# A change to a kernel

A Trainium2 kernel in raw Bass. Each change is traced through the code before it is run; then its result is given, and at the end why.

## The inputs

From the reference program:

~~~python
D_MODEL = 1024
BATCH = 1
SEQ = 256
DEPTH = 2
CTX_LEN = 256
GRID_W = 64
N_EVEN = (DEPTH + 1) // 2
N_ODD = DEPTH // 2
EPS = 1e-6
CONV_W = 3
SSD_HEADS = 8
SSD_HEAD_DIM = 64
SSD_INNER = SSD_HEADS * SSD_HEAD_DIM
SSD_GROUPS = 2
SSD_STATE = 64
SSD_CHUNK = 128
SSD_CONV_DIM = SSD_INNER + 2 * SSD_GROUPS * SSD_STATE
ATT_Q_HEADS = 8
ATT_KV_HEADS = 2
ATT_HEAD_DIM = 64
ATT_BLOCK = 128
WINDOW = 128
ROPE_THETA = 10000.0
ML_HEADS = 8
ML_QK_DIM = 64
ML_V_DIM = 128
ML_CHUNK = 128
ML_INNER = ML_HEADS * ML_V_DIM
ML_QKV = 2 * ML_HEADS * ML_QK_DIM + ML_INNER
N_EXPERTS = 16
N_GROUPS = 4
TOPK_GROUP = 1
TOP_K = 2
D_EXPERT = 512
EVEN_SIZES = (SSD_INNER, SSD_CONV_DIM, 2 * SSD_HEADS, ATT_Q_HEADS * ATT_HEAD_DIM, ATT_KV_HEADS * ATT_HEAD_DIM, ATT_KV_HEADS * ATT_HEAD_DIM)
EVEN_IN = sum(EVEN_SIZES)
EVEN_MIX = SSD_INNER + ATT_Q_HEADS * ATT_HEAD_DIM
ODD_SIZES = (ML_QKV, ML_INNER, 2 * ML_HEADS, 2 * ML_HEADS)
ODD_IN = sum(ODD_SIZES)
~~~

The reference program's inputs, by name, type and shape:

~~~text
x: float32 [1, 256, 1024]
c: float32 [1, 1024]
ctx: float32 [1, 256, 1024]
c_ctx: float32 [1024]
router_w: float32 [1024, 16]
router_b: float32 [16]
norm_mix: float32 [2, 1024]
norm_ffn: float32 [2, 1024]
w_mod: float32 [2, 1024, 6144]
b_mod: float32 [2, 6144]
ev_w_in: float32 [1, 1024, 2064]
ev_conv_w: float32 [1, 3, 768]
ev_conv_b: float32 [1, 768]
ev_dt_bias: float32 [1, 2, 8]
ev_a_log: float32 [1, 2, 8]
ev_d_skip: float32 [1, 8]
ev_ssd_norm: float32 [1, 512]
ev_q_norm: float32 [1, 64]
ev_k_norm: float32 [1, 64]
ev_sink: float32 [1, 8]
ev_w_out: float32 [1, 1024, 1024]
od_w_in: float32 [1, 1024, 3104]
od_conv_w: float32 [1, 3, 2048]
od_conv_b: float32 [1, 2048]
od_igate_b: float32 [1, 2, 8]
od_fgate_b: float32 [1, 2, 8]
od_head_norm: float32 [1, 1024]
od_w_out: float32 [1, 1024, 1024]
moe_w1: float32 [2, 16, 1024, 512]
moe_w3: float32 [2, 16, 1024, 512]
moe_w2: float32 [2, 16, 512, 1024]
~~~

## The kernel

This version passes the check below. Parts that the changes do not touch are left out, as marked.

~~~python
import concourse.bass as bass
from concourse import mybir
from concourse.alu_op_type import AluOpType as ALU
import numpy as np
F32 = mybir.dt.float32
BF16 = mybir.dt.bfloat16
U32 = mybir.dt.uint32
ACT = mybir.ActivationFunctionType
AX = mybir.AxisListType
P = 128
D = 1024
KD = D // P
NT = 4
TOK = NT * P
STREAM = 256
# ... lines 16 to 26 left out
DV = 128
VA = DV + 1
E = 16
FE = 512
KF = FE // P
RMAX = TOK // P
NCOL = RMAX * E
NSLOT = 4
MSLOT = 8
ARENA_SLOTS = range(2, 6)
# ... lines 37 to 41 left out
def hybrid_program(nc, x, c, ctx, c_ctx, router_w, router_b, norm_mix, norm_ffn, w_mod, b_mod,
# ... lines 43 to 47 left out
    def S(name):
        if name not in sems:
            sems[name] = nc.alloc_semaphore(name)
        return sems[name]
# ... lines 52 to 57 left out
    def sb(name, shape, dt=F32):
        return nc.alloc_sbuf_tensor(name, shape, dt)
    ring = sb("ring", [P, NSLOT, 4096])
    xres = sb("xres", [P, NT, D])
    cf = sb("cf", [P, const_f.shape[1]])
    cb = sb("cb", [P, const_b.shape[1]], BF16)
    colsa = sb("colsa", [P, 72])
    colsb = sb("colsb", [P, 64])
    spad = sb("spad", [P, KD, 32])
    bcol = sb("bcol", [P, 4, 2 * MODC])
# ... lines 68 to 74 stand in the diff
    ssdn = sb("ssdn", [P, SSD_IN])
    qkw = sb("qkw", [P, 10, 64])
    hnorm = sb("hnorm", [P, D])
    stat = sb("stat", [P, 64])
# ... lines 79 to 93 stand in the diff
    edesc = cf[:, 144:160]
    tokid = cf[:, 160:164]
# ... lines 96 to 107 stand in the diff
    arena = sb("arena", [P, AREA])
    def view(at, shape, dt=F32):
        n = int(np.prod(shape))
        assert at + n <= AREA, (at + n, AREA)
        v = arena[:, at:at + n]
        names = "abcd"[:len(shape)]
        if len(shape) == 1:
            return v
        return v.rearrange(f"p ({' '.join(names)}) -> p {' '.join(names)}", **dict(zip(names, shape)))
# ... lines 117 to 140 left out
    qT = view(4096, [4, TOK])
    kT2 = view(6144, [2, TOK])
    kdup = view(7168, [NT, 4, 64])
    ptb = [view(16384 + 2048 * i, [4, 2, 2, P]) for i in range(2)]
# ... lines 145 to 154 stand in the diff
    def cols(w, a, b):
        return w[:, a:b].rearrange("(k p) n -> p k n", p=P), (b - a) * KD
# ... lines 157 to 171 left out
    def slot(i, n, k=KD):
        return ring[:, i % NSLOT, 0:k * n].rearrange("p (k n) -> p k n", k=k)
# ... lines 174 to 180 stand in the diff
        if e == 0:
            return int(kind == "w3")
# ... lines 183 to 193 left out
    pe_more, act_more, dve_more, pool_more, sp_more = (counter() for _ in range(5))
    pe, act, dve, pool, sp = nc.tensor, nc.scalar, nc.vector, nc.gpsimd, nc.sync
    def dve_step(ins):
        ins.then_inc(S("dve_step"), 1)
        dve.wait_ge(*dve_more("dve_step"))
    def act_step(ins):
        ins.then_inc(S("act_step"), 1)
        act.wait_ge(*act_more("act_step"))
    def pool_step(ins):
        ins.then_inc(S("pool_step"), 1)
        pool.wait_ge(*pool_more("pool_step"))
# ... lines 205 to 213 left out
    PARAMS = [
# ... lines 215 to 219 left out
    ]
    PARAMS += [
# ... lines 222 to 228 stand in the diff
        (ssdn[:, :], ev_ssd_norm[0].partition_broadcast(P)),
        (qkw[:, 0, :], ev_q_norm[0].partition_broadcast(P)),
        (qkw[:, 8, :], ev_k_norm[0].partition_broadcast(P)),
        (hnorm[:, :], od_head_norm[0].partition_broadcast(P)),
# ... lines 233 to 238 left out
    PARAMS_IN = 16 * len(PARAMS)
    def act_setup():
        act.wait_ge(*act_more("cols_ready"))
        act.activation(stat2[:, 0, 0:16], colsa[:, 32:48], ACT.Exp, scale=-1.0).then_inc(S("c_exp"), 1)
    def act_setup_rest():
        act.wait_ge(S("params"), PARAMS_IN)
        act.activation(rowpar[:, 4:5], rowpar[:, 1:2], ACT.Exp).then_inc(S("c_exp"), 1)
    def pe_setup():
        pe.wait_ge(S("first_params"), 16 * len(FIRST_PARAMS))
        pe.transpose(psum[:, 0, 0:16], rc[0:16, :], ident[0:16, 0:16]).then_inc(S("cols_full"), 1)
    def pe_setup_rest():
        pe.wait_ge(S("params"), PARAMS_IN)
# ... lines 251 to 253 left out
        for b in range(4):
            mm = pe.transpose(psum[:, 5, P + 2 * MODC * b:P + 2 * MODC * (b + 1)], brow[0:2 * MODC, P * b:P * b + P],
                              ident[0:2 * MODC, 0:2 * MODC])
# ... lines 257 to 262 stand in the diff
        dve.wait_ge(*dve_more("cols_ready"))
        dve.wait_ge(*dve_more("c_exp"))
# ... lines 265 to 298 left out
    def act_mod(m):
        act.wait_ge(*act_more("mod_full"))
        if m > 0:
            act.wait_ge(*act_more("modcol_full"))
        act.activation(modrow[:], bank(7), ACT.Copy).then_inc(S("modrow_ready"), 1)
# ... lines 304 to 332 left out
    def act_rstd(n):
        v, y = stat2[:, 0, 0:n], stat2[:, 1, 0:n]
        act.wait_ge(*act_more("var_ready"))
# ... lines 336 to 359 left out
    def act_evac_ht(l, which, tiles, k):
        act.wait_ge(*act_more("ht_full", 1 if k == 0 else 2))
        for dst, src, a, b in ht_halves(l, which, tiles, k):
# ... lines 363 to 397 left out
    def pe_in_even():
        done, at = [], None
        for i, (kind, b, who) in enumerate(IN_EVEN):
# ... lines 401 to 403 left out
            bk = i % 6
            pos = EV0 + {"xbc": b // 4, "dt": 1, "kv": 2, "q": 3, "z": 4}[kind]
            if pos != at:
                weights_here(pos)
                at = pos
# ... lines 409 to 424 left out
        for i, (kind, b, who) in enumerate(IN_EVEN):
# ... lines 426 to 438 left out
    def act_conv():
        for b in range(6):
            act.wait_ge(*act_more("conv_ready"))
            act.activation(xbcT[:, b, :], xbcT[:, b, :], ACT.Silu).then_inc(S("conv_done"), 1)
    def dve_conv(dst, src, wcol, bcol):
        dst = dst.rearrange("p (s n) -> p s n", s=src.shape[1])
# ... lines 445 to 498 left out
    def act_log1p_exp(e):
        act.wait_ge(*act_more("row_dve"))
        act.activation(e, e, ACT.Exp, scale=-1.0).then_inc(S("row_act"), 1)
    def act_log1p_ln(w):
        act.wait_ge(*act_more("row_dve"))
        act.activation(w, w, ACT.Ln).then_inc(S("row_act"), 1)
    def rows(a, q):
# ... lines 506 to 533 left out
    def act_ssd_rows():
# ... lines 535 to 537 left out
        act.wait_ge(*act_more("row_dve"))
# ... lines 539 to 569 left out
    def act_ssd_prepare():
        act.wait_ge(S("qk_normed"), 1)
        for t in range(NT):
            act.wait_ge(*act_more("pre_full"))
            act.activation(xs[:, t, :], bank(t), ACT.Copy).then_inc(S("xs_ready"), 1)
        act.wait_ge(*act_more("pre_full", 6))
        act.activation(eb.rearrange("p s r -> p (s r)"), bank(3, 4 * ROWS), ACT.Copy).then_inc(S("xs_ready"), 1)
# ... lines 577 to 650 left out
    def act_ssd():
        for i in range(8):
            for g in range(2):
                act.wait_ge(*act_more("arg_ready"))
# ... lines 655 to 657 left out
    def dve_ssd():
        for i, (st, d) in enumerate(SSD_ITER):
# ... lines 660 to 665 left out
            if st < 3:
                dve.wait_ge(*dve_more("state_full"))
                for g in range(2):
                    a = slice(64 * g, 64 * g + 64)
                    v = sbd[d][a, 256 * g:256 * g + 256]
                    col = DIR1 * d + 4 * g
# ... lines 672 to 702 left out
    def act_ssd_out():
        for t in range(NT):
            act.wait_ge(*act_more("yz_ready"))
# ... lines 706 to 854 left out
    def act_grow(streams, rows):
        for s in streams:
            for half in range(2):
                act.wait_ge(*act_more("grow_full"))
                act.activation(rows[s][:, 512 * half:512 * half + 512], bank(6 + half), ACT.Copy).then_inc(S("grow_done"), 1)
# ... lines 860 to 923 left out
    def pe_in_odd():
# ... lines 925 to 928 left out
        def transposes(j):
            kind, b = IN_ODD[j]
            pe.wait_ge(S("conv_done"), 6 + j + 1)
            bk = 4 + j % 2
# ... lines 933 to 938 left out
        at = None
        for j, (kind, b) in enumerate(IN_ODD):
            bk = (j + 2) % 4
# ... lines 942 to 946 left out
            if pos != at:
                weights_here(pos)
                at = pos
# ... lines 950 to 971 left out
    def act_in_odd():
        act_log1p_exp(rows(sqo, 2))
        act.wait_ge(*act_more("raw_cleared"))
        act_more("in_full", EVEN_FILLS + 2)
        def silu(j):
            kind, b = IN_ODD[j]
            v = accv[:, j % 4, :] if kind == "v" else (qTo if kind == "q" else kTo)[:, b, :]
            act.wait_ge(*act_more("conv_ready"))
            act.activation(v, v, ACT.Silu).then_inc(S("conv_done"), 1)
        for j, (kind, b) in enumerate(IN_ODD):
# ... lines 982 to 985 left out
            act.wait_ge(*act_more("in_full"))
            if j >= 4:
                act.wait_ge(S("conv_ready"), 6 + j - 3)
            bk = (j + 2) % 4
            if kind == "q":
                act.activation(rawo[:, j % 4, 1, 1:STREAM + 1], bank(bk, STREAM), ACT.Copy).then_inc(S("raw_ready"), 1)
# ... lines 992 to 997 left out
        for n in range(4):
            act.wait_ge(*act_more("in_full"))
            act.activation(og[:, n % 2, 512 * (n // 2):512 * (n // 2) + 512], bank((18 + n) % 4), ACT.Tanh, scale=0.5
                           ).then_inc(S("og_done"), 1)
    def dve_in_odd():
# ... lines 1003 to 1014 left out
        def tok(j):
# ... lines 1016 to 1018 left out
            dst = ktok[:, :, P * b:P * b + P] if kind == "k" else vaug[:, :, b, 0:DV]
            dve.tensor_copy(dst, src).then_inc(S("tok_done"), 1)
        for j, (kind, b) in enumerate(IN_ODD):
# ... lines 1022 to 1043 left out
    def dve_od_rows():
# ... lines 1045 to 1072 left out
        for q in (b, w4, d5):
            last = dve.memset(q[:, 0:STREAM], 0.0)
            dve_step(last) if q is not d5 else last.then_inc(S("row_dve"), 1)
# ... lines 1076 to 1081 left out
    def act_od_rows():
        v, f, b, w4, d5 = (rows(sqo, q) for q in range(5))
        act.wait_ge(*act_more("row_dve"))
# ... lines 1085 to 1087 left out
        act.activation(w4, w4, ACT.Exp, scale=-1.0)
        act.activation(d5, d5, ACT.Exp)
        act.activation(SPA[:, 0:3], SPA[:, 0:3], ACT.Exp).then_inc(S("row_act"), 1)
    def pe_ml_prepare():
# ... lines 1092 to 1102 left out
        for n in range(4):
            t, odd = n // 2, n % 2
# ... lines 1105 to 1189 left out
    def dve_ml():
# ... lines 1191 to 1208 left out
        for i, (st, d) in enumerate(SSD_ITER):
            t = tile_of(st, d)
            if st >= 2:
# ... lines 1212 to 1230 left out
                dst = hacc[:, t - 2, :] if d == first_dir(t) else num
# ... lines 1232 to 1251 left out
    def act_ml():
        for i in range(4):
            for g in range(2):
                act.wait_ge(*act_more("arg_ready"))
# ... lines 1256 to 1275 left out
    def act_ml_out():
        for t in OUT_ORDER:
            act_rstd(H)
            for half in range(2):
                act.wait_ge(*act_more("cat_full"))
                act.activation(catT[:, 4 * half:4 * half + 4, P * (t + 2):P * (t + 3)], bank(2 * t + half).rearrange("p (b n) -> p b n", b=4),
                               ACT.Copy).then_inc(S("cat_act"), 1)
    def rtv(at, shape):
# ... lines 1284 to 1293 stand in the diff
        mm.then_inc(S("score4_full"), 1)
        pe.wait_ge(*pe_more("srow_ready"))
# ... lines 1296 to 1313 left out
            mm = pe.matmul(psum[:, 6, E * NT:E * NT + E], onesb, mk[:, j, :], start=j == 0, stop=j == len(tiles) - 1)
        mm.then_inc(S("pos_full"), 1)
# ... lines 1316 to 1324 stand in the diff
        act.wait_ge(S("modcol_full"), 2 * MODC)
        act.activation(modrow[:, 0:n], bank(4, n), ACT.Copy).then_inc(S("srow_ready"), 1)
        act.wait_ge(*act_more("neg_ready"))
        v = rtv(0, [NT, E])[:, 0:len(tiles), :]
        act.activation(v, v, ACT.Exp, scale=-1.0).then_inc(S("sig_exp"), 1)
        for i, t in enumerate(tiles):
            act.wait_ge(*act_more("back_full"))
            act.activation(htok[:, t, :].rearrange("p (b n) -> p b n", b=2), psum[:, 2 * (i % 2):2 * (i % 2) + 2, :], ACT.Copy
# ... lines 1333 to 1345 stand in the diff
        mx, mn, c23 = (rtv(448 + 32 * j, [NT, 4, 2])[:, 0:n] for j in range(3))
# ... lines 1347 to 1353 stand in the diff
        dve.tensor_reduce(sc, bank(5, P * n).rearrange("p (t g r) -> p t r g", t=n, g=4)[:, :, 0:E, :], AX.X, ALU.add
# ... lines 1355 to 1382 left out
        dve.tensor_tensor(maskb[:, 0:n, :], oh1, oh2, ALU.add).then_inc(S("mask_ready"), 1)
# ... lines 1384 to 1391 stand in the diff
            dve_step(dve.tensor_tensor(t16, pos, oh, ALU.mult))
            dve_step(dve.tensor_reduce(p1[:, :, j:j + 1], t16, AX.X, ALU.add))
            dve.tensor_tensor(slot1[:, j, 0:n, :], bc(iotab.unsqueeze(1), n, P), bc(p1[:, :, j:j + 1], n, P), ALU.is_equal
                              ).then_inc(S("dve_step" if j == 0 else "slot1_ready"), 1)
            if j == 0:
# ... lines 1397 to 1406 stand in the diff
        dve_step(dve.scalar_tensor_tensor(p1, q1, -float(P), p1, ALU.mult, ALU.add))
# ... lines 1408 to 1415 stand in the diff
            dve_step(dve.tensor_reduce(one[:, :, j:j + 1], t16, AX.X, ALU.add))
        dve_step(dve.tensor_tensor(s1, one[:, :, 0:1], one[:, :, 1:2], ALU.add))
        dve_step(dve.reciprocal(s1, s1))
# ... lines 1419 to 1428 stand in the diff
        pool.wait_ge(S("hstored"), 16 * (NT * l + n))
    def pool_table(l, tiles):
# ... lines 1431 to 1444 stand in the diff
    def expert_weights(l, kind, e):
        w, landed, n = home(l, load_of(kind, e))
        pe.wait_ge(landed, n)
# ... lines 1448 to 1463 stand in the diff
    def either(eng, l, e, full, narrow):
        with eng.If(long_list(eng, l, e)):
            full(l, e)
# ... lines 1467 to 1496 stand in the diff
        w = expert_weights(l, "w2", e)
# ... lines 1498 to 1511 left out
    def pe_moe(l):
# ... lines 1513 to 1612 stand in the diff
            sp.wait_ge(*wait)
        sp.dma_start(dst, src).then_inc(S(f"w_ready{pos % NSLOT}"), 16)
# ... lines 1615 to 1618 left out
    EXPERT_USES = [(kind, sem) for kind, sem in (("w1", "h1_full"), ("w3", "h3_full"), ("w2", "y_full"))]
    def used_by_moe(l):
        at = {}
        for e in range(E):
            for kind, sem in EXPERT_USES:
                at[load_of(kind, e)] = (sem, E * l + e + 1)
# ... lines 1625 to 1641 left out
    def sp_before(l):
        if l == 0:
            for dst, src in FIRST_PARAMS:
                sp.dma_start(dst, src).then_inc(S("first_params"), 16)
        srcs, base = (before0, 0) if l == 0 else (before1, OD0)
        for i, (src, _) in enumerate(srcs):
            sp_load(base + i, src, free_wait(base + i))
            if l == 0 and i == 2:
                for dst, src in TOKENS:
                    sp.dma_start(dst, src).then_inc(S("tokens_in"), 16)
            if l == 0 and i == NSLOT - 1:
                sp.wait_ge(S("zeroed"), 1)
                for dst, src in PARAMS:
                    sp.dma_start(dst, src).then_inc(S("params"), 16)
    def sp_moe(l):
        order = sorted((load_of(kind, e), kind, e) for kind in ("w1", "w3", "w2") for e in range(E))
        for i, kind, e in order:
            src = expert_src(l, kind, e)
            dst, landed, _ = home(l, i)
            free = arena_free(l, i) if i % MSLOT in ARENA_SLOTS else free_wait(ring_pos(l, i))
            sp.wait_ge(*free)
            sp.dma_start(dst.rearrange("p (k n) -> p k n", k=src.shape[1]), src).then_inc(landed, 16)
    def extra_rounds(eng, l, tiles, body, ahead=None):
        eng.wait_ge(S("rows_ready"), l + 1)
        longest = eng.value_load(flag[0:1, l:l + 1], min_val=0, max_val=TOK)
# ... lines 1667 to 1673 left out
    def extra(l, name):
        return S(f"extra_{name}{l}")
    XPOS = [MOE_BASE[l] + IN_RING for l in range(2)]
    def sp_extra(l, tiles):
        def ahead():
            sp.wait_ge(S("y_full"), E * (l + 1))
        def body(r, e, n):
            sp.wait_ge(S("rows_ready"), l + 1)
            sp.wait_ge(extra(l, "turn"), n + 1)
            for i, kind in enumerate(("w1", "w3", "w2")):
                src = expert_src(l, kind, e)
                dst = ring[:, (XPOS[l] + i) % NSLOT, :].rearrange("p (k n) -> p k n", k=src.shape[1])
                sp.dma_start(dst, src).then_inc(extra(l, "w"), 16)
            sp.wait_ge(S("rows_ready"), l + 1)
            sp.wait_ge(extra(l, "y"), n + 1)
        extra_rounds(sp, l, tiles, body, ahead)
# ... lines 1690 to 1710 stand in the diff
            for j in range(2):
                w = slot(XPOS[l] + j, 512)
                for k in range(KD):
                    mm = pe.matmul(bank(j), xT[0][:, k, :], w[:, k, :], start=k == 0, stop=k == KD - 1)
# ... lines 1715 to 1721 stand in the diff
            for half in range(2):
                for k in range(KF):
                    mm = pe.matmul(bank(2 + half), aT[0][:, k, :], w[:, k, 512 * half:512 * half + 512], start=k == 0, stop=k == KF - 1)
            mm.then_inc(extra(l, "y"), 1)
        extra_rounds(pe, l, tiles, body, lambda: pe_drained(l))
# ... lines 1727 to 1746 stand in the diff
            dve.tensor_copy(yb[0][:, 0:512], bank(2))
            dve.tensor_copy(yb[0][:, 512:1024], bank(3)).then_inc(extra(l, "yout"), 1)
        extra_rounds(dve, l, tiles, body)
    def ybuf(j, i):
        return view(9216 + 1024 * (2 * i + j), [D])
# ... lines 1752 to 1781 stand in the diff
            last = i == len(tiles) - 1
# ... lines 1783 to 1792 left out
    with nc.Block() as block:
        @block.sync
        def _(eng):
# ... lines 1796 to 1801 left out
            for i, t in enumerate(LAT):
                sp.wait_ge(S("comb_done"), NT + i + 1)
                sp.dma_start(out[0, P * i:P * i + P, :], xres[:, t, :]).then_inc(S("stored"), 16)
            sp.wait_ge(S("stored"), 32)
# ... lines 1806 to 1824 left out
        def _(eng):
# ... lines 1826 to 1833 left out
            act.wait_ge(*act_more("raw_cleared"))
# ... lines 1835 to 1909 left out
        def _(eng):
# ... lines 1911 to 1939 left out
            pe_extra(1, LAT)
# ... lines 1941 to 1947 stand in the diff
    f[:, 160:164] = np.arange(P)[:, None] + P * np.arange(NT)
# ... lines 1949 to 1952 left out
    ang = np.concatenate([(pos // 64)[:, None] * inv, (pos // 64)[:, None] * inv,
                          (pos % 64)[:, None] * inv, (pos % 64)[:, None] * inv], axis=1).astype(np.float32)
    cos, sin = np.cos(ang), np.sin(ang)
    sin[:, 0:16] *= -1
# ... lines 1957 to 1966 stand in the diff
    b[:, 2 * P:3 * P] = i[:, None] < i[None, :]
    b[:, 384:896] = np.tile(np.where(i[:, None] > i[None, :], NEG, 0.0), (1, 4))
    b[:, 896:1408] = np.tile(np.where(i[:, None] < i[None, :], NEG, 0.0), (1, 4))
# ... lines 1970 to 1993 left out
~~~

## The check

Each version is built for the chip and then run in the instruction-level simulator with its race detector on. The run must end, and the outputs must be finite and agree with the reference within bounds. A version can fail by a data race, a semaphore race, a deadlock, NaN or inf, wrong values, a read of memory that it has not written, or a refusal by the build. The simulator fills memory that was never written with NaN and refuses most reads of bytes that still belong to an earlier tile.

## Change 1, to the kernel above

~~~diff
--- before.py
+++ after.py
@@ -68,7 +68,6 @@
     modrow = sb("modrow", [P, 512])
     mcol = sb("mcol", [P, 2, 48, 2])
     acol = sb("acol", [P, 2, 2, 2, KD])
-    rw = sb("rw", [P, KD, E])
     rbias = sb("rbias", [P, E])
     rowpar = sb("rowpar", [ROWS, 8])
     brd = sb("brd", [P, 8 + 8])
@@ -79,15 +78,16 @@
     stat2 = sb("stat2", [P, 3, 64])
     zrow = sb("zrow", [P, NCOL], U32)
     idx = sb("idx", [P, NCOL], U32)
-    idxg = sb("idxg", [P, 1], U32)
+    idxg = sb("idxg", [P, 2], U32)
+    idxl = sb("idxl", [P, 6, E], U32)
     flag = sb("flag", [1, 2], U32)
     cnts = sb("cnts", [1, 2 * (E + 1)], U32)
     rt = sb("rt", [P, 816])
     rw32 = sb("rw32", [P, KD, 32])
     tok32 = sb("tok32", [P, NT], U32)
+    pair32 = sb("pair32", [P, 2, NT], U32)
     maskb = sb("maskb", [P, NT, E], BF16)
     gatew = sb("gatew", [P, NT, 2])
-    rowy = sb("rowy", [P, NT, 2], U32)
     rowi = sb("rowi", [P, NT, 2], U32)
     ident = cf[:, 0:P]
     eiota = cf[:, 128:144]
@@ -96,12 +96,14 @@
     ones = cf[:, 164:164 + P]
     cosb = cf[:, 292:292 + 128].rearrange("p (t n) -> p t n", t=2)
     sinb = cf[:, 420:420 + 128].rearrange("p (t n) -> p t n", t=2)
+    listsum = cf[0:3 * E, 548:596].rearrange("p (l e) -> p l e", l=3)
+    listadd = cf[:, 596:602]
     identb = cb[:, 0:P]
     onesb = cb[:, P:2 * P]
     upper = cb[:, 2 * P:3 * P]
     decmask = [cb[:, 384 + 512 * d:384 + 512 * (d + 1)] for d in range(2)]
     iotab = cb[:, 2432:2432 + P]
-    tokparts = cb[:, 2560:2560 + 2 * NT].rearrange("p (t a) -> p t a", t=NT)
+    tokparts = cb[:, 2560:2560 + 6 * NT].rearrange("p (j t a) -> p j t a", j=2, t=NT)
     attmask = [cb[:, 1408 + 512 * i:1408 + 512 * (i + 1)] for i in range(2)]
     room = (nc.sbuf_bytes_remaining() if callable(nc.sbuf_bytes_remaining) else nc.sbuf_bytes_remaining) // 4
     AREA = room - 64
@@ -145,10 +147,10 @@
     pbuf = [view(20480 + 512 * i, [TOK]) for i in range(3)]
     att = view(23296, [4, NT * H])
     slot1 = view(8192, [512]).bitcast(BF16).rearrange("p (j t s) -> p j t s", j=2, t=NT)
-    tokat = view(8704, [128]).bitcast(BF16).rearrange("p (j t a e) -> p j t a e", j=2, t=NT, a=2)
+    tokat = view(8704, [192]).bitcast(BF16).rearrange("p (j t a e) -> p j t a e", j=2, t=NT, a=3)
     hdram = [nc.dram_tensor(f"hdram{l}", [n, D], F32, kind="Internal").ap() for l, n in enumerate((TOK, STREAM))]
-    ydram = [nc.dram_tensor(f"ydram{l}", [n * E, D], F32, kind="Internal").ap() for l, n in enumerate((TOK, STREAM))]
-    table = [nc.dram_tensor(f"table{l}", [NCOL * P, 1], U32, kind="Internal").ap() for l in range(2)]
+    ydram = [nc.dram_tensor(f"ydram{l}", [2 * n, D], F32, kind="Internal").ap() for l, n in enumerate((TOK, STREAM))]
+    table = [[nc.dram_tensor(f"table{l}{a}", [NCOL * P, 1], U32, kind="Internal").ap() for a in "xy"] for l in range(2)]
     psum = nc.alloc_psum_tensor("psum", [P, 8, 512], F32)
     def bank(b, n=512):
         return psum[:, b, 0:n]
@@ -174,7 +176,9 @@
     def expert_src(l, kind, e):
         w = {"w1": moe_w1, "w3": moe_w3, "w2": moe_w2}[kind][l]
         we = w[e] if isinstance(e, int) else w[bass.ds(e, 1)].rearrange("a d n -> (a d) n")
-        return we.rearrange("(k p) n -> p k n", p=P)
+        if kind == "w2":
+            return we.rearrange("(g p k) n -> p g (k n)", g=2, p=P)
+        return we.rearrange("(p k) n -> p k n", p=P)
     def load_of(kind, e):
         if kind == "w2":
             return 3 * E - 1 if e == E - 1 else 3 * e + 4
@@ -222,7 +226,7 @@
         (r1[0:16, :], norm_mix.rearrange("l (b n) -> (l b) n", n=P)),
         (r1[16:32, :], norm_ffn.rearrange("l (b n) -> (l b) n", n=P)),
         (brow[0:2 * MODC, :], b_mod.rearrange("l (c n) -> (l c) n", n=512)),
-        (rw[:, :, :], router_w.rearrange("(k p) e -> p k e", p=P)),
+        (rw32[:, :, 0:E], router_w.rearrange("(k p) e -> p k e", p=P)),
         (rbias[:, :], router_b.partition_broadcast(P)),
         (brd[:, 0:8], ev_d_skip[0].partition_broadcast(P)),
         (brd[:, 8:16], ev_sink[0].partition_broadcast(P)),
@@ -257,6 +261,7 @@
         mm.then_inc(S("cols_full"), 1)
     def dve_setup():
         dve_step(dve.memset(spad[:], 0.0))
+        dve_step(dve.memset(rw32[:], 0.0))
         dve.memset(rowpar[:], 0.0).then_inc(S("zeroed"), 1)
         dve.wait_ge(*dve_more("cols_full"))
         dve.tensor_copy(colsa[:, 32:48], psum[:, 0, 0:16]).then_inc(S("cols_ready"), 1)
@@ -1284,10 +1289,13 @@
         n = int(np.prod(shape))
         names = "abcd"[:len(shape)]
         return rt[:, at:at + n].rearrange(f"p ({' '.join(names)}) -> p {' '.join(names)}", **dict(zip(names, shape)))
+    HALF = P // 2
+    lrow = view(0, [6, P])[0:3 * E]
+    NOWHERE = 1e6
     def pe_router(l, tiles):
         n = P * len(tiles)
         c0 = P * tiles[0]
-        pe.wait_ge(S("zeroed"), 2)
+        pe.wait_ge(S("params"), PARAMS_IN)
         for k in range(KD):
             j = 32 * (k % 4)
             mm = pe.matmul(psum[j:j + 32, 4, 0:n], rw32[:, k, :], hT[:, k, c0:c0 + n], start=k < 4, stop=k >= 4)
@@ -1316,9 +1324,14 @@
         pe.wait_ge(*pe_more("slot1_ready"))
         for j in range(2):
             for i in range(len(tiles)):
-                mm = pe.matmul(psum[:, 7, 0:2 * E], slot1[:, j, i, :], tokat[:, j, i, :, :].rearrange("p a e -> p (a e)"),
+                mm = pe.matmul(psum[0:3 * E, 7, 0:P], tokat[:, j, i, :, :].rearrange("p a e -> p (a e)"), slot1[:, j, i, :],
                                start=j == 0 and i == 0, stop=j == 1 and i == len(tiles) - 1)
         mm.then_inc(S("table_full"), 1)
+        for bk, g0, g1 in ((3, 0, 4), (2, 4, 6)):
+            pe.wait_ge(*pe_more("lrow_ready"))
+            for g in range(g0, g1):
+                mm = pe.matmul(psum[:, bk, E * g:E * (g + 1)], lrow[:, g, :], listsum[:, max(0, g - 3), :], start=True, stop=True)
+            mm.then_inc(S("table_full"), 1)
     def act_router(l, tiles):
         n = P * len(tiles)
         act.wait_ge(*act_more("score4_full"))
@@ -1333,13 +1346,16 @@
                            ).then_inc(S("back_act"), 1)
             act.wait_ge(*act_more("back_act"))
             act.dma_start(hdram[l][P * i:P * i + P, :], htok[:, t, :]).then_inc(S("hstored"), 16)
+        act.wait_ge(S("lrow_ready"), 2 * l + 1)
+        act.activation(lrow[:, 4, :], psum[0:3 * E, 7, 0:P], ACT.Copy)
+        act.activation(lrow[:, 5, :].rearrange("p (h n) -> p h n", h=2),
+                       psum[0:3 * E, 7, 0:HALF].unsqueeze(1).broadcast_to([3 * E, 2, HALF]), ACT.Copy).then_inc(S("lrow_ready"), 1)
     def dve_router_setup():
-        dve_step(dve.memset(rw32[:], 0.0))
-        dve.wait_ge(S("params"), PARAMS_IN)
         dve_step(dve.tensor_copy(tok32[:], tokid))
+        for j in range(2):
+            dve_step(dve.tensor_scalar(pair32[:, j, :], tokid, 2.0, 2.0 + j, ALU.mult, ALU.add))
         dve_step(dve.memset(zrow[:], 0))
-        dve_step(dve.memset(cnts[:], 0))
-        dve.tensor_copy(rw32[:, :, 0:E], rw[:]).then_inc(S("zeroed"), 1)
+        dve.memset(cnts[:], 0).then_inc(S("zeroed"), 1)
     def dve_router(l, tiles):
         n = len(tiles)
         sc, bi, mb, oh1, oh2, t16, u16 = (rtv(64 * j, [NT, E])[:, 0:n] for j in range(7))
@@ -1347,7 +1363,7 @@
         gs, eq, gsel = (rtv(544 + 16 * j, [NT, 4])[:, 0:n] for j in range(3))
         one, p1, e1, q1, r1_ = (rtv(600 + 8 * j, [NT, 2])[:, 0:n] for j in range(5))
         s1, s2, big = (rtv(640 + 8 * j, [NT, 1])[:, 0:n] for j in range(3))
-        cmax = rtv(800, [1])
+        cmax = rtv(808, [1])
         def bc(v, *shape):
             return v.broadcast_to([P, *shape])
         dve.wait_ge(*dve_more("scol_full"))
@@ -1384,8 +1400,8 @@
         for j, oh in enumerate((oh1, oh2)):
             dve_step(dve.tensor_tensor(t16, bc(eiota.unsqueeze(1), n, E), oh, ALU.mult))
             dve_step(dve.tensor_reduce(e1[:, :, j:j + 1], t16, AX.X, ALU.add))
-            for a in range(2):
-                dve_step(dve.tensor_tensor(tokat[:, j, 0:n, a, :], oh, bc(tokparts[:, 0:n, a:a + 1], n, E), ALU.mult))
+            dve_step(dve.tensor_tensor(tokat[:, j, 0:n], oh.unsqueeze(2).broadcast_to([P, n, 3, E]),
+                                       tokparts[:, j, 0:n].unsqueeze(3).broadcast_to([P, n, 3, E]), ALU.mult))
         dve.wait_ge(*dve_more("pos_full"))
         pos = psum[:, 6, 0:E * n].rearrange("p (t e) -> p t e", t=n)
         for j, oh in enumerate((oh1, oh2)):
@@ -1397,10 +1413,17 @@
                 dve.wait_ge(*dve_more("dve_step"))
         dve_step(dve.tensor_copy(cnts[0:1, (E + 1) * l:(E + 1) * l + E], psum[0:1, 6, E * NT:E * NT + E]))
         dve_step(dve.tensor_reduce(cmax, psum[:, 6, E * NT:E * NT + E], AX.X, ALU.max))
-        dve_step(dve.memset(idx[:, E:E + 1], 0))
         dve.wait_ge(*dve_more("table_full"))
-        dve_step(dve.tensor_copy(rt[:, 704:704 + 2 * E], psum[:, 7, 0:2 * E]))
-        dve.tensor_tensor(idx[:, 0:E], rt[:, 704:704 + E], rt[:, 704 + E:704 + 2 * E], ALU.add).then_inc(S("idx_in"), 1)
+        dve.tensor_copy(lrow[:, 0:4, :].rearrange("p g (a i) -> p g a i", a=4),
+                        psum[0:3 * E, 7, 0:P].rearrange("p (g i) -> p g i", g=4).unsqueeze(2).broadcast_to([3 * E, 4, 4, 32])
+                        ).then_inc(S("lrow_ready"), 1)
+        for bk, g0, g1 in ((3, 0, 4), (2, 4, 6)):
+            dve.wait_ge(*dve_more("table_full"))
+            lists = psum[:, bk, E * g0:E * g1].rearrange("p (l e) -> p l e", e=E)
+            fix = rtv(704, [6, E])[:, g0:g1]
+            dve_step(dve.tensor_scalar(fix, lists, 0.0, NOWHERE, ALU.is_equal, ALU.mult))
+            dve_step(dve.tensor_tensor(fix, fix, listadd[:, g0:g1].unsqueeze(2).broadcast_to([P, g1 - g0, E]), ALU.add))
+            dve.tensor_tensor(idxl[:, g0:g1], fix, lists, ALU.add).then_inc(S("idx_in"), 1)
         dve_step(dve.tensor_scalar(q1, p1, float(P), None, ALU.is_ge))
         for r in range(2, RMAX):
             dve_step(dve.scalar_tensor_tensor(q1, p1, float(P * r), q1, ALU.is_ge, ALU.add))
@@ -1408,8 +1431,6 @@
         dve_step(dve.scalar_tensor_tensor(q1, q1, float(E), e1, ALU.mult, ALU.add))
         dve_step(dve.scalar_tensor_tensor(r1_, p1, float(NCOL), q1, ALU.mult, ALU.add))
         dve_step(dve.tensor_copy(rowi[:, 0:n, :], r1_))
-        dve_step(dve.scalar_tensor_tensor(r1_, q1, float(P), p1, ALU.mult, ALU.add))
-        dve_step(dve.tensor_copy(rowy[:, 0:n, :], r1_))
         dve.tensor_copy(flag[:, l:l + 1], cmax[0:1, :]).then_inc(S("rows_ready"), 1)
         for j, oh in enumerate((oh1, oh2)):
             dve_step(dve.tensor_tensor(t16, sc, oh, ALU.mult))
@@ -1419,10 +1440,8 @@
         dve_step(dve.tensor_tensor(gatew[:, 0:n, :], one, bc(s1, n, 2), ALU.mult))
     def pool_zero(l):
         pool.wait_ge(S("zeroed"), 2)
-        pool.dma_start(table[l].rearrange("(p n) a -> p (n a)", p=P), zrow[:]).then_inc(S("dram_zeroed"), 16)
-        pool.wait_ge(S("params"), PARAMS_IN)
-        rest = ydram[l][0:E * P, :].rearrange("(e h r) n -> h r e n", e=E, h=2)[1]
-        pool.dma_start(rest, hnorm[0:HALF, :].unsqueeze(1).broadcast_to([HALF, E, D])).then_inc(S("dram_zeroed"), 16)
+        for t in table[l]:
+            pool.dma_start(t.rearrange("(p n) a -> p (n a)", p=P), zrow[:]).then_inc(S("dram_zeroed"), 16)
     def pool_dispatch(l, tiles):
         n = len(tiles)
         pool.wait_ge(S("dram_zeroed"), 32 * (l + 1))
@@ -1431,14 +1450,23 @@
         n = len(tiles)
         for i in range(n):
             for j in range(2):
-                pool.indirect_dma_start(table[l], bass.IndirectOffsetOnAxis(ap=rowi[:, i, j:j + 1], axis=0),
-                                        tok32[:, i:i + 1], None).then_inc(S(f"scattered{l}"), 16)
-        pool.wait_ge(S(f"scattered{l}"), 32 * n)
-        pool.dma_start(idx[:], table[l].rearrange("(p n) a -> p (n a)", p=P)).then_inc(S(f"scattered{l}"), 16)
-        pool.wait_ge(S(f"scattered{l}"), 32 * n + 16)
-    xg = [view(1024 * i, [D]) for i in range(2)]
-    xT = [view(2048 + 1024 * i, [KD, P]) for i in range(2)]
-    sil = [view(4096 + 512 * i, [FE]) for i in range(2)]
+                for t, v in ((table[l][0], tok32[:, i:i + 1]), (table[l][1], pair32[:, j, i:i + 1])):
+                    pool.indirect_dma_start(t, bass.IndirectOffsetOnAxis(ap=rowi[:, i, j:j + 1], axis=0), v, None
+                                            ).then_inc(S(f"scattered{l}"), 16)
+        pool.wait_ge(S(f"scattered{l}"), 64 * n)
+        for t, v in zip(table[l], (idx[:], idy)):
+            pool.dma_start(v, t.rearrange("(p n) a -> p (n a)", p=P)).then_inc(S(f"scattered{l}"), 16)
+        pool.wait_ge(S(f"scattered{l}"), 64 * n + 32)
+        pool_step(pool.tensor_copy(idyf, idy))
+        pool_step(pool.tensor_scalar(idyt, idyf, 0.0, NOWHERE, ALU.is_equal, ALU.mult))
+        pool_step(pool.tensor_scalar(idyf, idyf, -2.0, None, ALU.add))
+        pool_step(pool.tensor_tensor(idyf, idyf, idyt, ALU.add))
+        pool_step(pool.tensor_copy(idy, idyf))
+    idy = rt[:, 0:NCOL].bitcast(U32)
+    idyf, idyt = rt[:, 64:64 + NCOL], rt[:, 128:128 + NCOL]
+    NX = 3
+    xq = [view(1024 * i, [D]) for i in range(NX)]
+    xT = [view(3072 + 1024 * i, [KD, P]) for i in range(2)]
     ah = [view(5120 + 512 * i, [FE]) for i in range(2)]
     aT = [view(6144 + 512 * i, [KF, P]) for i in range(2)]
     yb = [view(7168 + 1024 * i, [D]) for i in range(2)]
@@ -1448,16 +1476,9 @@
         return w.rearrange("p (k n) -> p k n", k=KD if kind != "w2" else KF)
     def half_count(l, e):
         return 16 * (E // 2 * l + e // 2 + 1)
-    def pe_xt(l, e):
-        b = e % 2
-        pe.wait_ge(S(f"gathered{b}"), half_count(l, e))
-        if e > 0:
-            pe.wait_ge(S("xt_act"), E * l + e)
-            pe.wait_ge(S("xt_dve"), E * l + e)
-        for k in range(KD):
-            mm = pe.transpose(psum[:, 4 + k // 4, P * (k % 4):P * (k % 4) + P], xg[b][:, P * k:P * k + P], ident)
-        mm.then_inc(S("xt_full"), 1)
-    HALF = P // 2
+    def gathered(l, e):
+        in_layer = len(range(e % NX, E, NX))
+        return S(f"gathered{e % NX}"), 64 * (in_layer * l + e // NX + 1)
     def long_list(eng, l, e):
         i = (E + 1) * l + e
         return eng.value_load(cnts[0:1, i:i + 1], min_val=0, max_val=TOK) > HALF
@@ -1467,30 +1488,34 @@
         with eng.Else():
             narrow(l, e)
         eng.end_ifs()
+    def hbank(e, j):
+        return 4 * (e % 2) + j
     def pe_h(l, e, narrow=False):
         b = e % 2
         for j, (kind, done, free) in enumerate((("w1", "h1_full", "sil_done"), ("w3", "h3_full", "a_done"))):
             w = expert_weights(l, kind, e)
             if j == 0:
-                pe.wait_ge(S("xt_act"), E * l + e + 1)
-                pe.wait_ge(S("xt_dve"), E * l + e + 1)
-            if e > 0:
-                pe.wait_ge(S(free), E * l + e)
+                pe.wait_ge(S("xt_done"), E * l + e + 1)
+            if e > 1:
+                pe.wait_ge(S(free), E * l + e - 1)
             for k in range(KD):
                 if narrow:
                     for g in range(2):
-                        mm = pe.matmul(psum[64 * g:64 * g + 64, j, 0:256], xT[b][:, k, 0:64], w[:, k, 256 * g:256 * g + 256],
+                        mm = pe.matmul(psum[64 * g:64 * g + 64, hbank(e, j), 0:256], xT[b][:, k, 0:64], w[:, k, 256 * g:256 * g + 256],
                                        start=k == 0, stop=k == KD - 1)
                 else:
-                    mm = pe.matmul(bank(j), xT[b][:, k, :], w[:, k, :], start=k == 0, stop=k == KD - 1)
+                    mm = pe.matmul(bank(hbank(e, j)), xT[b][:, k, :], w[:, k, :], start=k == 0, stop=k == KD - 1)
             mm.then_inc(S(done), 1)
+    def ah_block(v, k, narrow):
+        g, odd = (0, k) if narrow else (k // 2, k % 2)
+        return v[:, 256 * g:256 * g + 256].rearrange("p (n k) -> p k n", k=2)[:, odd, :]
     def pe_at(l, e, narrow=False):
         b = e % 2
         pe.wait_ge(S("a_done"), E * l + e + 1)
         if e > 0:
             pe.wait_ge(S("at_done"), E * l + e)
         for k in range(2 if narrow else KF):
-            mm = pe.transpose(psum[:, 6, P * k:P * k + P], ah[b][:, P * k:P * k + P], ident)
+            mm = pe.transpose(psum[:, 6, P * k:P * k + P], ah_block(ah[b], k, narrow), ident)
         mm.then_inc(S("at_full"), 1)
     def pe_y(l, e, narrow=False):
         b = e % 2
@@ -1513,100 +1538,89 @@
         def both(stage, e):
             either(pe, l, e, stage, lambda l, e: stage(l, e, narrow=True))
         pe.wait_ge(S("rows_ready"), l + 1)
-        pe_xt(l, 0)
         for e in range(E):
             both(pe_h, e)
             if e > 0:
                 both(pe_y, e - 1)
-            if e < E - 1:
-                pe_xt(l, e + 1)
             both(pe_at, e)
         both(pe_y, E - 1)
     def flat(v):
         return v.rearrange("p k n -> p (k n)")
     def act_moe(l):
-        def xt(e):
-            act.wait_ge(S("xt_full"), E * l + e + 1)
-            if e >= 2:
-                act.wait_ge(S("h3_full"), E * l + e - 1)
-            act.activation(flat(xT[e % 2][:, 0:4, :]), bank(4), ACT.Copy).then_inc(S("xt_act"), 1)
         def y(e):
             act.wait_ge(S("y_full"), E * l + e + 1)
             if e >= 2:
-                act.wait_ge(S(f"ystored{e % 2}"), 2 * half_count(l, e - 2))
+                act.wait_ge(S(f"ystored{e % 2}"), half_count(l, e - 2))
             act.activation(yb[e % 2][:, 0:512], bank(2), ACT.Copy).then_inc(S("y_act"), 1)
-        xt(0)
         for e in range(E):
             act.wait_ge(S("h1_full"), E * l + e + 1)
             if e >= 2:
-                act.wait_ge(S("a_done"), E * l + e - 1)
-            act.activation(sil[e % 2], bank(0), ACT.Silu).then_inc(S("sil_done"), 1)
+                act.wait_ge(S("at_full"), E * l + e - 1)
+            act.activation(ah[e % 2], bank(hbank(e, 0)), ACT.Silu).then_inc(S("sil_done"), 1)
             if e > 0:
                 y(e - 1)
-            if e < E - 1:
-                xt(e + 1)
         y(E - 1)
     def dve_moe(l):
         def xt(e):
-            dve.wait_ge(S("xt_full"), E * l + e + 1)
+            dve.wait_ge(*gathered(l, e))
             if e >= 2:
                 dve.wait_ge(S("h3_full"), E * l + e - 1)
-            dve.tensor_copy(flat(xT[e % 2][:, 4:8, :]), bank(5)).then_inc(S("xt_dve"), 1)
+            dve.transpose(xT[e % 2].rearrange("p k (g i) -> p g k i", g=4),
+                          xq[e % NX].rearrange("p (g j k) -> p g k j", g=4, k=KD)).then_inc(S("xt_done"), 1)
         def y(e):
             dve.wait_ge(S("y_full"), E * l + e + 1)
             if e >= 2:
-                dve.wait_ge(S(f"ystored{e % 2}"), 2 * half_count(l, e - 2))
+                dve.wait_ge(S(f"ystored{e % 2}"), half_count(l, e - 2))
             dve.tensor_copy(yb[e % 2][:, 512:1024], bank(3)).then_inc(S("y_dve"), 1)
         xt(0)
+        xt(1)
         for e in range(E):
             b = e % 2
             dve.wait_ge(S("sil_done"), E * l + e + 1)
             dve.wait_ge(S("h3_full"), E * l + e + 1)
-            if e >= 2:
-                dve.wait_ge(S("at_full"), E * l + e - 1)
-            dve.tensor_tensor(ah[b], sil[b], bank(1), ALU.mult).then_inc(S("a_done"), 1)
+            dve.tensor_tensor(ah[b], ah[b], bank(hbank(e, 1)), ALU.mult).then_inc(S("a_done"), 1)
+            if e < E - 2:
+                xt(e + 2)
             if e > 0:
                 y(e - 1)
-            if e < E - 1:
-                xt(e + 1)
             dve.wait_ge(S("at_full"), E * l + e + 1)
             if e >= 2:
                 dve.wait_ge(S("y_full"), E * l + e - 1)
             dve.tensor_copy(flat(aT[b]), bank(6)).then_inc(S("at_done"), 1)
         y(E - 1)
-    def gather_x(l, b, col, sem, free=None, n=P):
-        if free is not None:
-            name, v = free
-            v = v if isinstance(v, int) else pool.to_reg(v)
-        pool.wait_ge(S("idx_in"), l + 1)
-        if free is not None:
-            pool.wait_ge(name, v)
-        pool.indirect_dma_start(xg[b][0:n, :], None, hdram[l], bass.IndirectOffsetOnAxis(ap=col[0:n, :], axis=0)
-                                ).then_inc(S(sem), 16)
+    def xrows(l):
+        return hdram[l].rearrange("t (a n) -> (t a) n", a=4)
+    def yhalves(l):
+        return ydram[l].rearrange("r (h n) -> (r h) n", h=2)
+    def scatter_y(l, rows, src, col):
+        return pool.indirect_dma_start(rows, bass.IndirectOffsetOnAxis(ap=col, axis=0), src, None,
+                                       bounds_check=rows.shape[0] - 1, oob_is_err=False)
     def pool_moe(l):
-        gather_x(l, 0, idx[:, 0:1], "gathered0")
-        def y_store(l, e, n=P):
+        def x(e):
+            if e >= NX:
+                pool.wait_ge(S("xt_done"), E * l + e - NX + 1)
+            for g in range(4):
+                pool.indirect_dma_start(xq[e % NX][:, 256 * g:256 * g + 256], None, xrows(l),
+                                        bass.IndirectOffsetOnAxis(ap=idxl[:, g, e:e + 1], axis=0),
+                                        bounds_check=xrows(l).shape[0] - 1, oob_is_err=False
+                                        ).then_inc(S(f"gathered{e % NX}"), 16)
+        def y_store(l, e, narrow=False):
             pool.wait_ge(S("y_act"), E * l + e + 1)
             pool.wait_ge(S("y_dve"), E * l + e + 1)
-            dst = ydram[l][e * P:e * P + n, :]
-            src = yb[e % 2]
-            if n == HALF:
-                for h in range(2):
-                    pool.dma_start(dst[:, 512 * h:512 * h + 512], src[64 * h:64 * h + 64, 0:512]
-                                   ).then_inc(S(f"ystored{e % 2}"), 16)
+            if narrow:
+                dma = scatter_y(l, yhalves(l), yb[e % 2][:, 0:512], idxl[:, 5, e:e + 1])
             else:
-                for h in range(2):
-                    pool.dma_start(dst[:, 512 * h:512 * h + 512], src[:, 512 * h:512 * h + 512]
-                                   ).then_inc(S(f"ystored{e % 2}"), 16)
-        def x(l, e, n=P):
-            free = (S("xt_full"), E * l + e - 1) if e > 1 else None
-            gather_x(l, e % 2, idx[:, e:e + 1], f"gathered{e % 2}", free, n=n)
+                dma = scatter_y(l, ydram[l], yb[e % 2], idxl[:, 4, e:e + 1])
+            dma.then_inc(S(f"ystored{e % 2}"), 16)
+        pool.wait_ge(S("idx_in"), 2 * l + 1)
+        for e in range(2 + NX):
+            x(e)
         for e in range(E):
-            if e < E - 1:
-                either(pool, l, e + 1, x, lambda l, e: x(l, e, HALF))
+            if e + 2 + NX < E:
+                x(e + 2 + NX)
             if e > 0:
-                either(pool, l, e - 1, y_store, lambda l, e: y_store(l, e, HALF))
-        either(pool, l, E - 1, y_store, lambda l, e: y_store(l, e, HALF))
+                either(pool, l, e - 1, y_store, lambda l, e: y_store(l, e, narrow=True))
+        either(pool, l, E - 1, y_store, lambda l, e: y_store(l, e, narrow=True))
     def sp_load(pos, src, wait=None):
         dst = ring[:, pos % NSLOT, 0:src.shape[1] * src.shape[2]].rearrange("p (k n) -> p k n", k=src.shape[1])
         if wait is not None:
@@ -1690,21 +1704,24 @@
     def pool_extra(l, tiles):
         def ahead():
             for b in range(2):
-                pool.wait_ge(S(f"ystored{b}"), 2 * 16 * 8 * (l + 1))
-                pool.wait_ge(S(f"gathered{b}"), 16 * 8 * (l + 1))
+                pool.wait_ge(S(f"ystored{b}"), 16 * 8 * (l + 1))
             pool_table(l, tiles)
         def body(r, e, n):
-            pool.tensor_copy(idxg[:, 0:1], idx[:, bass.ds(r * E + e, 1)]).then_inc(extra(l, "turn"), 1)
-            gather_x(l, 0, idxg[:, 0:1], f"extra_gathered{l}", (extra(l, "turn"), n + 1))
+            pool.tensor_copy(idxg[:, 0:1], idx[:, bass.ds(r * E + e, 1)])
+            pool.tensor_copy(idxg[:, 1:2], idy[:, bass.ds(r * E + e, 1)]).then_inc(extra(l, "turn"), 1)
+            pool.wait_ge(extra(l, "turn"), pool.to_reg(n + 1))
+            pool.indirect_dma_start(xq[0], None, hdram[l], bass.IndirectOffsetOnAxis(ap=idxg[:, 0:1], axis=0)
+                                    ).then_inc(extra(l, "gathered"), 16)
             pool.wait_ge(extra(l, "yout"), n + 1)
-            pool.dma_start(ydram[l][bass.ds((r * E + e) * P, P), :], yb[0]).then_inc(extra(l, "stored"), 16)
+            scatter_y(l, ydram[l], yb[0], idxg[:, 1:2]).then_inc(extra(l, "stored"), 16)
             pool.wait_ge(extra(l, "stored"), n * 16 + 16)
         extra_rounds(pool, l, tiles, body, ahead)
     def pe_extra(l, tiles):
         def body(r, e, n):
             pe.wait_ge(extra(l, "gathered"), n * 16 + 16)
             for k in range(KD):
-                mm = pe.transpose(psum[:, 4 + k // 4, P * (k % 4):P * (k % 4) + P], xg[0][:, P * k:P * k + P], ident)
+                mm = pe.transpose(psum[:, 4 + k // 4, P * (k % 4):P * (k % 4) + P],
+                                  xq[0].rearrange("p (n k) -> p k n", k=KD)[:, k, :], ident)
             mm.then_inc(extra(l, "xt"), 1)
             pe.wait_ge(extra(l, "w"), n * 48 + 48)
             pe.wait_ge(extra(l, "xtout"), n + 1)
@@ -1715,7 +1732,7 @@
             mm.then_inc(extra(l, "h"), 1)
             pe.wait_ge(extra(l, "a"), n + 1)
             for k in range(KF):
-                mm = pe.transpose(psum[:, 6, P * k:P * k + P], ah[0][:, P * k:P * k + P], ident)
+                mm = pe.transpose(psum[:, 6, P * k:P * k + P], ah_block(ah[0], k, False), ident)
             mm.then_inc(extra(l, "at"), 1)
             pe.wait_ge(extra(l, "atout"), n + 1)
             w = slot(XPOS[l] + 2, D, KF)
@@ -1727,20 +1744,18 @@
     def pe_drained(l):
         pe.wait_ge(S("y_act"), E * (l + 1))
         pe.wait_ge(S("y_dve"), E * (l + 1))
-        pe.wait_ge(S("xt_act"), E * (l + 1))
-        pe.wait_ge(S("xt_dve"), E * (l + 1))
     def act_extra(l, tiles):
         def body(r, e, n):
             act.wait_ge(extra(l, "xt"), n + 1)
             act.activation(flat(xT[0][:, 0:4, :]), bank(4), ACT.Copy)
             act.activation(flat(xT[0][:, 4:8, :]), bank(5), ACT.Copy).then_inc(extra(l, "xtout"), 1)
             act.wait_ge(extra(l, "h"), n + 1)
-            act.activation(sil[0], bank(0), ACT.Silu).then_inc(extra(l, "sil"), 1)
+            act.activation(ah[0], bank(0), ACT.Silu).then_inc(extra(l, "sil"), 1)
         extra_rounds(act, l, tiles, body)
     def dve_extra(l, tiles):
         def body(r, e, n):
             dve.wait_ge(extra(l, "sil"), n + 1)
-            dve.tensor_tensor(ah[0], sil[0], bank(1), ALU.mult).then_inc(extra(l, "a"), 1)
+            dve.tensor_tensor(ah[0], ah[0], bank(1), ALU.mult).then_inc(extra(l, "a"), 1)
             dve.wait_ge(extra(l, "at"), n + 1)
             dve.tensor_copy(flat(aT[0]), bank(6)).then_inc(extra(l, "atout"), 1)
             dve.wait_ge(extra(l, "y"), n + 1)
@@ -1752,30 +1767,22 @@
     COMB = [0, NT]
     def pool_combine(l, tiles):
         for b in range(2):
-            pool.wait_ge(S(f"ystored{b}"), 2 * 16 * 8 * (l + 1))
-        longest = pool.value_load(flag[0:1, l:l + 1], min_val=0, max_val=TOK)
-        with pool.If(longest > P):
-            pool_gather_y(l, tiles, ydram[l])
-        with pool.Else():
-            pool_gather_y(l, tiles, ydram[l][0:E * P, :])
-        pool.end_ifs()
-    def pool_gather_y(l, tiles, src):
+            pool.wait_ge(S(f"ystored{b}"), 16 * 8 * (l + 1))
         for i in range(len(tiles)):
-            for j in range(2):
-                pool.indirect_dma_start(ybuf(j, i), None, src, bass.IndirectOffsetOnAxis(ap=rowy[:, i, j:j + 1], axis=0)
-                                        ).then_inc(S(f"yback{i}"), 16)
+            pool.dma_start(view(9216 + 2048 * i, [2 * D]), ydram[l].rearrange("(t p j) n -> t p (j n)", p=P, j=2)[i]
+                           ).then_inc(S(f"yback{i}"), 16)
     def pool_combine_add(tiles):
         for i, t in enumerate(tiles[:-1]):
             pool.wait_ge(*pool_more("y_gated"))
             pool.tensor_tensor(xres[:, t, :], xres[:, t, :], ybuf(0, i), ALU.add).then_inc(S("comb_done"), 1)
     def act_combine(l, tiles):
         for i in range(len(tiles)):
-            act.wait_ge(*act_more(f"yback{i}", 32))
+            act.wait_ge(*act_more(f"yback{i}", 16))
             act.activation(ybuf(0, i), ybuf(0, i), ACT.Copy, scale=gatew[:, i, 0:1]).then_inc(S("y1_scaled"), 1)
     def dve_combine(l, tiles):
         dve.wait_ge(S("grow_done"), GROW_AFTER[l][1])
         for i, t in enumerate(tiles):
-            dve.wait_ge(*dve_more(f"yback{i}", 32))
+            dve.wait_ge(*dve_more(f"yback{i}", 16))
             dve.wait_ge(*dve_more("y1_scaled"))
             y = ybuf(0, i)
             dve_step(dve.scalar_tensor_tensor(y, ybuf(1, i), gatew[:, i, 1:2], y, ALU.mult, ALU.add))
@@ -1941,7 +1948,7 @@
             pe_grow(1, 1, (0,))
     return len(sems)
 def constants():
-    f = np.zeros((P, 548), np.float32)
+    f = np.zeros((P, 602), np.float32)
     f[:, 0:P] = np.eye(P)
     f[:, 128:144] = np.arange(E)
     f[:, 144:160] = E - np.arange(E)
@@ -1957,10 +1964,19 @@
     sin[:, 32:48] *= -1
     f[:, 292:420] = cos.reshape(2, P, 64).transpose(1, 0, 2).reshape(P, 128)
     f[:, 420:548] = sin.reshape(2, P, 64).transpose(1, 0, 2).reshape(P, 128)
-    b = np.zeros((P, 2560 + 2 * NT), np.float32)
+    for l, (token, choice) in enumerate(((4, 0), (2, 1), (4, 2))):
+        for part, scale in enumerate((token, token, choice)):
+            f[E * part:E * (part + 1), 548 + E * l:548 + E * (l + 1)] = scale * np.eye(E)
+    f[:, 596:600] = (np.arange(P) // 32 - 4)[:, None]
+    f[:, 600] = -2
+    f[:, 601] = np.arange(P) // 64 - 4
+    b = np.zeros((P, 2560 + 6 * NT), np.float32)
     b[:, 2432:2560] = np.arange(P)
-    b[:, 2560::2] = P * np.arange(NT)
-    b[:, 2561::2] = np.arange(P)[:, None]
+    for j in range(2):
+        at = 2560 + 3 * NT * j
+        b[:, at:at + 3 * NT:3] = P * np.arange(NT)
+        b[:, at + 1:at + 3 * NT:3] = np.arange(P)[:, None] + 1
+        b[:, at + 2:at + 3 * NT:3] = j
     i = np.arange(P)
     b[:, 0:P] = np.eye(P)
     b[:, P:2 * P] = 1.0
~~~

### Trace

1. The hunks in order.
- `rw` goes; the router parameter DMA targets `rw32[:, :, 0:E]`; the `rw32` memset moves to `dve_setup`.
- `idxl` [P,6,16], `pair32`, `listsum` and `listadd` are new; `idxg` becomes [P,2]; `rowy` goes; `tokparts` and `tokat` gain a third part.
- `ydram` becomes [2n, D]; `table` becomes two tables per layer.
- Expert weights use layout `(p k)`, and `w2` uses `(g p k)`.
- `lrow = view(0, [6, P])[0:3 * E]`; the table matmul writes bank 7 transposed; list matmuls write banks 3 and 2; semaphore `lrow_ready` is new and `idx_in` rises twice per layer.
- `xq` has three buffers at arena 0..3071; `xT` is at 3072..5119; `sil` goes; `ah` is scaled in place.
- h uses banks 0,1,4,5; `xt_done` replaces `xt_act`, `xt_dve` and `xt_full`.
- Gathers and y scatters are indirect with bounds; extra rounds and combine follow the new layout. The constants grow to 602 and 2560+24 columns.

2. `rw32`: `dve_step(dve.memset(rw32[:], 0.0))` precedes the memset that raises `zeroed`. SP has `sp.wait_ge(S("zeroed"), 1)` before PARAMS, and PE now waits for `PARAMS_IN`. Zero columns 16..31 and loaded columns 0..15 are both ordered. `zeroed` still reaches 2 after `tok32`, `pair32`, `zrow` and `cnts`, each earlier write stepped. Closed.

3. List values. `tokat` holds 2·4·3·16 = 384 bf16, which is 192 words, at 8704..8895. The parts are 128t, p+1 and j, all exact in bf16. The matmul puts 48 rows by 128 slots in bank 7. `listsum` for g=0..3 gives 4(tok+1), and `listadd` gives p//32−4, hence 4·tok+quarter. g=4 gives 2(tok+1)+j−2. g=5 gives 4(tok+1)+2j−4+p//64. An empty slot sums to 0 and gains 1e6, beyond every bound. The bounds are 2047 or 1023 for `xrows`, and `rows.shape[0] - 1` for y. The values agree.

4. Does the Vector transpose produce x^T? The Trainium skill (VectorE) says it transposes 32×32 blocks only. Partition 32q+i, block g of `xq` holds token slot 32g+i, channels 256q+8j+k. The output at partition 32q+j, k, column 32g+i therefore holds channel 8p+k. `we.rearrange("(p k) n -> p k n", p=P)` has the same order. `lrow[:, 0:4]` repeats 32 slots four times across `a`, which gives each quarter its slot list. Correct.

5. `w2` and `ah_block`: full block k=3 takes columns 256+2n+1, and `w2` block 3 holds f = 256+2p+1. In a narrow expert, partition group g holds columns 256g+c, so block k is f=256g+2n+k, block 2g+k of the weights. The narrow body of `pe_y` is left out, but this is the block numbering its operand had before. The extra rounds use `xq[0]` as "(n k)" and `ah_block(..., False)`; both match.

6. MoE loop counts. Pool issues x(0..4) first. x(3) waits `xt_done` 1 and x(4) waits 2, both supplied by `xt(0)` and `xt(1)`. At e=0, x(5) waits 3, supplied by DVE's `xt(2)` after a(0). At e=7, x(12) waits 10, supplied by `xt(9)` in DVE trip 7; the preceding y(5) waits for the store of expert 3, issued in pool trip 4. At e=10, x(15) waits 13, `xt(12)` in trip 10. No cycle appears. `gathered0` receives 6·64 per layer and the others 5·64, as `in_layer` counts. The next expert's use of one `gathered` semaphore comes after the previous expert's four gathers were consumed, so two experts do not mix their increments.

7. Reuse. h(2) writes bank 0 after `sil_done` ≥ 1 and bank 1 after `a_done` ≥ 1. ACT overwrites `ah[0]` at e=2 after `at_full` ≥ 1. `xT[0]` is rewritten after `h3_full` ≥ 1. Stores add 16 per expert, 128 per parity per layer, as combine waits. `pool_combine` loads 2D per partition at 9216+2048i, matching `ybuf(0,i)` and `ybuf(1,i)`; `yback` is then 16. Closed.

8. Out-of-bounds gather rows leave earlier arena bytes in `xq`. Do these reach an output? A stale token becomes its own column of `xT` and its own row of y, and its scatter index is out of bounds. No mixing among tokens occurs. Whether all of arena 0..3071 holds finite data depends on lines left out.

9. The router tail touches the arena as well. DVE copies `lrow[:, 0:4]`, raising `lrow_ready` to 2l+1. ACT waits for that and writes `lrow[:, 4, :]` and `lrow[:, 5, :]`, words 512..767, partitions 0..47, raising it to 2l+2. PE runs g=0..3 into bank 3 after the first value, raises `table_full`, then reads `lrow[:, 4]` and `lrow[:, 5]` after the second. The two increments of `lrow_ready` are chained, so that semaphore itself is sound.

10. Who may overwrite `lrow` then? DVE, after the bank 3 lists, raises `idx_in` to 2l+1; it has waited only for the bank 3 `table_full`. Pool has `pool.wait_ge(S("idx_in"), 2 * l + 1)` and immediately `x(0)`. For e=0 there is no `xt_done` wait. Its four gathers write `xq[0] = view(0, [D])`, words 0..1023, all partitions. g=2 writes exactly 512..767.

11. Does another path order it? Layer 0: pool needs `idx_in`=1; ACT's writes need `lrow_ready`=1; PE's g=4,5 matmuls need `lrow_ready`=2. DVE reaches `idx_in`=1 without waiting for ACT's copies or those matmuls. `hstored` comes from ACT DMAs issued before ACT's `lrow` writes, so it orders nothing here. `rows_ready` is waited for by PE, not by this pool code. The pool's later reads of `idxl[:, 4]` and `idxl[:, 5]` are safe through `y_act`, since PE waits for `rows_ready`, but that comes after the gather. The skill says engines synchronize only through semaphores. The overlap of pool's DMA write with PE's read, and with ACT's write, stays open. In time the gather has about 1 µs before its first byte, so the values may survive, while the ordering is absent.

12. Bank 3: ACT's last `back_full` copy (i odd) reads banks 2 and 3. Directly in front of the bank 3 list matmuls stands only the wait for DVE's `lrow_ready`. Bank 2 is covered by ACT's own increment; bank 3 is not by any printed line. The middle of `pe_router` is left out and may wait for `back_act`, so this remains a second, weaker suspicion.

13. Extra rounds: `idy`, `idyf` and `idyt` occupy `rt` 0..191. Pool writes them after all `ystored`, and DVE's router work precedes its MoE work. `cmax` at 808 is clear of `fix` at 704..799. Closed.

14. Ranking: the unordered reuse of arena words 512..767 (list rows against the first gather) is present in each layer on the printed lines; bank 3 comes second. Numerics and loop counts hold. The forecast is a data race, with doubt left for unseen pool or PE waits.

Verdict before the run: it fails with a data race (chance of passing: 32 in 100).

### Result

The version failed with a data race.

~~~text
RaceCondition: Single-core race (core 0)
WRITE(arena) without proper synchronization with prior op READ(arena) which is PE instruction #1104, but this WRITE is only synchronized with PE instructions through #1103. The current op is SDMA packets on SWDGE queue 0 (qPoolDynamic) engines 0,1,2,3,4,5,6,7,8,9,10,11,12,13,14,15 (#4 on engine 0).
Prior Instruction I-6622 :  PE Matmult wait:S[lrow_ready]>=2 out=[dt.float32@psum_set+1088:[[4096, 128], [1, 16]]] in=[dt.float32@cf_set+564:[[602, 48], [1, 16]], dt.float32@arena_set+512:[[25616, 48], [1, 128]]] start_tensor_calc=True stop_tensor_calc=True tile_size=(64, 128) tile_position=(0, 0) 
Current Instruction I-512 :  PL DMACopy out=[dt.float32@arena_set+512:[[25616, 128], [1, 256]]] in=[dt.float32@hdram0_set:[[256, 2048], [1, 256]], dt.uint32@idxl_set+32:[[96, 128], [1, 1]], R[Pool_val_2047_510]] queue=qPoolDynamic mode=Copy oob_is_err=False cce_op=AluOpType.bypass single_packet=False ant_dge_precooked=False  update:S[gathered0]+=16
~~~

## Trying a fix

Steps 9 to 11 found it: PE #1104, waiting `lrow_ready` >= 2, still reads arena+512 when `x(0)` writes there toward `gathered0`. `pool_moe` must wait for the second `idx_in` increment, which follows PE's bank 2 lists and ACT's copies.

~~~diff
--- before.py
+++ after.py
@@ -1613,5 +1613,5 @@
                 dma = scatter_y(l, ydram[l], yb[e % 2], idxl[:, 4, e:e + 1])
             dma.then_inc(S(f"ystored{e % 2}"), 16)
-        pool.wait_ge(S("idx_in"), 2 * l + 1)
+        pool.wait_ge(S("idx_in"), 2 * l + 2)
         for e in range(2 + NX):
             x(e)
~~~

DVE raises `idx_in` to 2l+2 only after the bank 2 `table_full`, which follows the PE matmuls on `lrow[:, 4]` and `lrow[:, 5]`, themselves behind ACT's `lrow_ready`. All readers and writers of `lrow` then precede the gather. DVE needs nothing from `pool_moe` to get there, so no cycle arises. What remains is a later fault the race hid: stale or unwritten `xq` rows, the indirect scatters, or the second layer. Those rest partly on left-out lines, so passing is likely but not sure. Chance of passing: 73 in 100.

The patched version passed the check.

The pass confirms the cause and that the wait closes the reported race; it was not run on a chip. The patch cures the fault and keeps the layout. It gives up the overlap of the first gathers with the bank 2 lists. Of the e=0 gathers only g=2 writes `lrow[:, 4]` and `lrow[:, 5]`, and the later gathers into `xq[0]` wait for `xt_done`. By the printed code, keeping the wait for 2l+1 and placing the wait for 2l+2 in front of that gather alone would have kept more of the overlap; this was not run.

## Why change 1 failed

The deciding rule is the code's own wait: `idx_in` at 2l+1 stands for bank 3's lists alone. Before the change `idx_in` rose once per layer, after the single bank 7 result was complete, and the copy that the list was summed from lay in `rt`, outside the gather's destination. The Trainium skill's architecture page calls unsynchronized concurrent access to one memory a real hazard. A chip could overwrite the y rows' list before PE reads it and scatter y to wrong places.

The trace in hindsight. Steps 10 and 11 decided it: they name the gather and the missing order against the matmuls on `lrow[:, 4]` and `lrow[:, 5]`.

Step 10 has one false phrase, "it has waited only for the bank 3 `table_full`". DVE had also waited for bank 7's, so for two of the three per layer; the missing one is bank 2's, and the finding stands.

Step 12's bank 3 doubt rested on left-out lines of `pe_router`. The patched version keeps those accesses unchanged and the check reported no race on them, which settles it for the checker only. Step 8's doubt about unwritten arena bytes rested on left-out lines too; the patched version passed with no NaN or unwritten read reported.

To carry over. When one wait is split so that a DMA or another engine's write may start after the first part of a staged result, check that its destination does not overlap scratch which the later parts still write or read, unless another wait orders it after them.
